# A change to a kernel

A Trainium2 kernel in Tile. Each change is traced through the code before it is run; then its result is given, and at the end why.

## The inputs

From the reference program:

~~~python
D_MODEL = 2048
BATCH = 1
SEQ = 1024
DEPTH = 2
GRID_W = 64
CTX_LEN = 256
HEAD_DIM = 128
HALF_DIM = HEAD_DIM // 2
AXIS_FREQS = HEAD_DIM // 4
ROPE_THETA = 10000.0
N_HEADS_A = 8
N_KV_A = 2
N_HEADS_B = 8
N_KV_B = 2
G_A = N_HEADS_A // N_KV_A
G_B = N_HEADS_B // N_KV_B
Q_BLOCK = 128
WINDOW = 128
BAND = Q_BLOCK + 2 * WINDOW
ATTN_SCALE = HEAD_DIM ** -0.5
NEG_INF = -1e30
Q_W = (N_HEADS_A + N_HEADS_B) * HEAD_DIM
KV_A_W = N_KV_A * HEAD_DIM
KV_B_W = N_KV_B * HEAD_DIM
KV_W = 2 * KV_A_W + 2 * KV_B_W
ATTN_WIDTH = Q_W
EVEN_IN = Q_W + KV_W + ATTN_WIDTH
POOL_WIDTH = D_MODEL
POOL_SIZES = (2, 4, 8, 16)
N_POOL_GROUPS = len(POOL_SIZES)
POOL_GROUP = POOL_WIDTH // N_POOL_GROUPS
ODD_IN = 2 * POOL_WIDTH
EPS = 1e-6
N_EVEN = (DEPTH + 1) // 2
N_ODD = DEPTH // 2
kernel_name = 'hybrid_dit_gqa_window_pool_prefix'
_drawn_inputs = setup_inputs
def setup_inputs(seed: int = 0) -> dict:
    key = jax.random.key(seed)
    ks = jax.random.split(key, 24)
    f32 = jnp.float32
    def nrm(k, shape, s):
        return jax.random.normal(k, shape, f32) * s
    return {
        'x': nrm(ks[0], (BATCH, SEQ, D_MODEL), 1.0),
        'c': nrm(ks[1], (BATCH, D_MODEL), 1.0),
        'ctx': nrm(ks[2], (BATCH, CTX_LEN, D_MODEL), 1.0),
        'c_ctx': nrm(ks[3], (D_MODEL,), 1.0),
        'ev_mod_w': nrm(ks[4], (N_EVEN, D_MODEL, 3 * D_MODEL), 0.5 * D_MODEL ** -0.5),
        'ev_mod_b': nrm(ks[5], (N_EVEN, 3 * D_MODEL), 0.02),
        'ev_pre_g': 1.0 + nrm(ks[6], (N_EVEN, D_MODEL), 0.05),
        'ev_post_g': 1.0 + nrm(ks[7], (N_EVEN, D_MODEL), 0.05),
        'ev_w_in': nrm(ks[8], (N_EVEN, D_MODEL, EVEN_IN), D_MODEL ** -0.5),
        'ev_q_norm': 1.0 + nrm(ks[9], (N_EVEN, HEAD_DIM), 0.05),
        'ev_k_norm': 1.0 + nrm(ks[10], (N_EVEN, HEAD_DIM), 0.05),
        'ev_sink': nrm(ks[11], (N_EVEN, N_HEADS_B), 0.5),
        'ev_w_out': nrm(ks[12], (N_EVEN, ATTN_WIDTH, D_MODEL), ATTN_WIDTH ** -0.5),
        'od_mod_w': nrm(ks[13], (N_ODD, D_MODEL, 3 * D_MODEL), 0.5 * D_MODEL ** -0.5),
        'od_mod_b': nrm(ks[14], (N_ODD, 3 * D_MODEL), 0.02),
        'od_pre_g': 1.0 + nrm(ks[15], (N_ODD, D_MODEL), 0.05),
        'od_post_g': 1.0 + nrm(ks[16], (N_ODD, D_MODEL), 0.05),
        'od_w_in': nrm(ks[17], (N_ODD, D_MODEL, ODD_IN), D_MODEL ** -0.5),
        'od_pool_w': nrm(ks[18], (N_ODD, N_POOL_GROUPS, POOL_GROUP, POOL_GROUP), POOL_GROUP ** -0.5),
        'od_pool_scale': 1.0 + nrm(ks[19], (N_ODD, POOL_WIDTH), 0.1),
        'od_w_out': nrm(ks[20], (N_ODD, POOL_WIDTH, D_MODEL), POOL_WIDTH ** -0.5),
    }
def setup_inputs(seed=0):
    import zlib
    import numpy as np
    out = dict(_drawn_inputs(seed))
    spreads = {}
    factors = {'ev_pre_g': 3.188,
     'ev_post_g': 3.586,
     'ev_q_norm': 8.0,
     'ev_k_norm': 8.0,
     'ev_sink': 64.0,
     'od_mod_b': 2.739,
     'od_pre_g': 2.758,
     'od_post_g': 3.972}
    for name, (base, spread) in spreads.items():
        noise = np.random.default_rng([zlib.crc32(name.encode()), seed]).standard_normal(out[name].shape)
        drawn = base * np.exp(spread * noise) if base else spread * noise
        out[name] = __import__('jax').numpy.asarray(drawn.astype(out[name].dtype))
    for name, factor in factors.items():
        out[name] = (out[name] * factor).astype(out[name].dtype)
    return out
~~~

## The kernel

This version passes the check below. Parts that the changes do not touch are left out, as marked.

~~~python
from contextlib import ExitStack
import numpy as np
import concourse.bass as bass
import concourse.tile as tile
from concourse import mybir
from concourse._compat import with_exitstack
F32 = mybir.dt.float32
F32R = mybir.dt.float32r
AF = mybir.ActivationFunctionType
ALU = mybir.AluOpType
AX = mybir.AxisListType
PSUM = bass.MemoryType.PSUM
P = 128
D = 2048
L = 1024
C = 256
KC = D // P
NH = 2
HL = L // NH
HD = 128
GRID_W = 64
EPS = 1e-6
SC = float(HD) ** -0.5
# ... lines 24 to 30 stand in the diff
    inv = np.float32(10000.0) ** (-np.arange(32, dtype=np.float32) / np.float32(32))
    ang = np.concatenate([row[:, None] * inv, col[:, None] * inv], axis=-1)
    cos, sin = np.cos(ang).T, np.sin(ang).T
    rope = np.stack([np.concatenate([cos, cos]), np.concatenate([sin, -sin])], axis=1)
    i, j = np.arange(P)[:, None], np.arange(P)[None, :]
    before, after, free = np.where(j >= i, 0.0, NEG), np.where(j <= i, 0.0, NEG), np.zeros((P, P))
    band = np.concatenate([before, free, free, free, before, free, after, free, free], axis=1)
    t = np.arange(L)
    edge = np.zeros((P, 4, 16))
    for g, w in enumerate(POOLS):
        n = np.clip(t + w // 2, 0, L) - np.clip(t - w // 2, 0, L)
        edge[:, g, :8] = w / n[:8]
        edge[:, g, 8:] = w / n[-8:]
    f = np.float32
    return {
        "ident": np.eye(P, dtype=f),
# ... lines 47 to 51 left out
def tile_backbone(ctx, tc, ins, out):
    nc = tc.nc
    x, ctx_in = ins["x"][0], ins["ctx"][0]
    const = ctx.enter_context(tc.tile_pool(name="const", bufs=1))
    def pool(stack, name, bufs=1, space=None, side=None):
        kw = {} if space is None else {"space": space}
        if side:
            kw["side"] = side
        return stack.enter_context(tc.tile_pool(name=name, bufs=bufs, reuse_waits="tile", **kw))
    def dram(shape, name):
        return tc.dram_tile(shape, F32, name=name)
    def f32(ap):
        return ap.bitcast(F32)
    load = nc.sync.dma_start
    store = nc.scalar.dma_start
    ident = const.tile([P, P], F32, name="ident")
    load(ident, ins["ident"])
    ones = const.tile([P, P], F32, name="ones")
# ... lines 70 to 72 left out
    pick = const.tile([P, 3], F32, name="pick")
# ... lines 74 to 79 left out
    sink = const.tile([P, 8], F32, name="sink")
    s0 = const.tile([P, KC, 2], F32, name="s0")
    b0 = const.tile([P, KC, 2], F32, name="b0")
# ... lines 83 to 87 left out
    EV_PRE, EV_B = v1[:, 32:48], v1[:, 48:80]
    OD_PRE, PSCALE, OD_B = v2[:, 0:16], v2[:, 16:32], v2[:, 32:64]
    QG, KG = v2[:, 64:65], v2[:, 65:66]
    hcd = [dram([P, 4, 2, C], f"hcd{j}") for j in range(4)]
    kd = [dram([P, 2, L + C], f"kd{j}") for j in range(4)]
    vd = [dram([P, 2, 10, P], f"vd{j}") for j in range(4)]
    qd = [[dram([P, 4, 4, 2, P], f"qd{g}_{n}") for n in range(NH)] for g in range(4)]
    zd = [[dram([P, 4, 4, P], f"zd{g}_{n}") for n in range(NH)] for g in range(4)]
    yd = [[dram([P, 4, 2, HL], f"yd{g}_{n}") for n in range(NH)] for g in range(4)]
    gpd = [[dram([1, 512], f"gpd{i}_{j}") for j in range(4)] for i in range(2)]
    x1d = [dram([P, D], f"x1d{t}") for t in range(8)]
    sd = [dram([P, HL], f"sd{m}") for m in range(4)]
    y1d = [[dram([P, 4, 2, HL], f"y1d{g}_{n}") for n in range(NH)] for g in range(4)]
    def split(dst_h, dst_l, src, hi="act", lo=None):
        if hi == "act":
            nc.scalar.copy(dst_h, src)
        else:
            nc.gpsimd.tensor_scalar(dst_h, src, 1.0, 1.0, op0=ALU.mult, op1=ALU.mult)
        (lo or nc.vector).tensor_tensor(dst_l, src, f32(dst_h), op=ALU.subtract)
    wp = pool(ctx, "w")
    def w_tiles(w, cols, kc=KC, hi="act"):
        nk = 1
        while 2 * nk * cols <= 1024 and 2 * nk <= kc:
            nk *= 2
        sub = max(1, WT // cols)
        for k0 in range(0, kc, nk):
            raw = wp.tile([P, 1024], F32, tag="wr", name="wr", bufs=2)
            raw = raw[:, : nk * cols]
            load(raw.rearrange("p (k m) -> p k m", k=nk), w[k0 * P : (k0 + nk) * P, :].rearrange("(k p) m -> p k m", p=P))
            for s in range(0, nk, sub):
                h = wp.tile([P, WT], F32R, tag="wh", name="wh", bufs=WB)[:, : sub * cols]
                l = wp.tile([P, WT], F32R, tag="wl", name="wl", bufs=WB)[:, : sub * cols]
# ... lines 120 to 129 stand in the diff
                            start=(k == 0 and i == 0), stop=(k == kc - 1 and i == 2),
                        )
    def newton(r, v, tp, n, tag):
        t = tp.tile([P, n], F32, tag=tag, name=tag, bufs=2)
        nc.scalar.activation(r, v, AF.Sqrt)
        nc.vector.reciprocal(r, r)
        nc.vector.tensor_tensor(t, r, r, op=ALU.mult)
        nc.vector.tensor_tensor(t, t, v, op=ALU.mult)
        nc.vector.tensor_scalar(t, t, -0.5, 1.5, op0=ALU.mult, op1=ALU.add)
        nc.vector.tensor_tensor(r, r, t, op=ALU.mult)
    def rstd_rows(r, ss, tp, n, tag):
        v = tp.tile([P, n], F32, tag=tag + "v", name=tag + "v", bufs=2)
        nc.vector.tensor_scalar(v, ss, 1.0 / D, EPS, op0=ALU.mult, op1=ALU.add)
        newton(r, v, tp, n, tag)
    with ExitStack() as st:
        actx = pool(st, "actx", 16)
        psg = pool(st, "psg0", 6, PSUM)
        psm = pool(st, "psm0", 2, PSUM)
        def mtile(name):
            return psm.tile([P, HL], F32, tag="m", name=name)
        s_p0 = st.enter_context(ExitStack())
        p0 = pool(s_p0, "p0", side="right")
        def columns(dst, parts):
            n = sum(k for _, k in parts)
            r = p0.tile([P, P], F32, tag="vr", name="vr")
            at = 0
            for ap, k in parts:
                load(r[at : at + k, :], ap.rearrange("(r p) -> r p", p=P))
                at += k
            t = mtile("vt")
# ... lines 160 to 165 left out
        with ExitStack() as s2:
            xp = pool(s2, "xp", 8)
            ssx = p0.tile([P, 8], F32, name="ssx")
            rx = p0.tile([P, 8], F32, name="rx")
            xt = []
            for t in range(8):
                a = xp.tile([P, D], F32, tag="x", name="x")
                load(a, x[t * P : (t + 1) * P, :])
                j = p0.tile([P, D], mybir.dt.bfloat16, tag="junk", name="junk")
                nc.scalar.activation(j, a, AF.Square, accum_out=ssx[:, t : t + 1])
                rstd_rows(rx[:, t : t + 1], ssx[:, t : t + 1], p0, 1, "nx")
                nc.vector.tensor_scalar(a, a, rx[:, t : t + 1], None, op0=ALU.mult)
                xt.append(a)
            xT = [actx.tile([P, NH, HL], F32, tag="a", name="xT") for _ in range(KC)]
            for n in range(NH):
                for k in range(KC):
                    t = mtile("tx")
                    for tb in range(4):
                        nc.tensor.transpose(t[:, tb * P : (tb + 1) * P], xt[4 * n + tb][:, k * P : (k + 1) * P], ident)
                    if k % 2:
                        nc.vector.tensor_copy(xT[k][:, n], t)
                    else:
                        nc.scalar.copy(xT[k][:, n], t)
        s_h = st.enter_context(ExitStack())
        acth = pool(s_h, "acth", 16)
        columns(v2, [
            (ins["od_pre_g"][0], 16), (ins["od_pool_scale"][0], 16), (ins["od_mod_b"][0][: 2 * D], 32),
            (ins["ev_q_norm"][0], 1), (ins["ev_k_norm"][0], 1),
        ])
        sink_r = p0.tile([1, 8], F32, name="sink_r")
        load(sink_r, ins["ev_sink"])
# ... lines 197 to 206 stand in the diff
                    for kk in range(2):
                        k, w = 2 * q + kk, raw[:, kk, :]
                        if k in on_pe:
                            nc.tensor.matmul(o[:2, :], lhsT=csil[:, k, :], rhs=w, start=k == on_pe[0], stop=False)
                        elif k == 0:
                            nc.vector.tensor_scalar(ac, w, csil[:, k, 0:1], None, op0=ALU.mult)
# ... lines 213 to 235 stand in the diff
                ws = []
                for n in range(NH):
                    w = p0.tile([P, HL], F32, tag="nw", name="nw", bufs=2)
                    nc.scalar.activation(w, xT[k][:, n], AF.Identity, bias=b0[:, k, 0:1], scale=s0[:, k, 0:1])
                    ws.append(w)
                hT[k] = [(acth if k < 8 else actx).tile([P, 2, HL], F32R, tag="a", name="h") for _ in range(NH)]
                for n in range(NH):
                    split(hT[k][n][:, 0], hT[k][n][:, 1], ws[n], "pool")
        w_in = ins["ev_w_in"][0]
        def project(c0, nm):
            outs = {(m, n): psg.tile([P, HL], F32, tag="g", name="g") for m in range(nm) for n in range(NH)}
            gemm(outs, w_tiles(w_in[:, c0 * P : (c0 + nm) * P], nm * P), lambda n, k, t: hT[k][n][:, t])
            return outs
        first = {(m, n): psg.tile([P, HL], F32, tag="g", name="g") for m in range(3) for n in range(NH)}
        tiles = w_tiles(w_in[:, : 3 * P], 3 * P)
        def first_part(j):
# ... lines 252 to 287 stand in the diff
        rope = ev.tile([P, 2, L], F32, name="rope_t")
        load(rope, ins["rope"])
        def etile(tag, bufs=1, dt=F32, shape=None):
            return ev.tile(shape or [P, HL], dt, tag=tag, name=tag, bufs=bufs)
        def rotated(src, n, g=None):
            a, t, r = etile("ra"), etile("rt"), etile("rr")
            cs, sn = (rope[:, i, n * HL : (n + 1) * HL] for i in range(2))
            for o, lo, i in ((a, 0, P), (t, 64, 0), (t, 0, 64)):
                if o is a:
                    os_, is_, tb = o, src, cs
                else:
                    os_, is_, tb = o[i : i + 64, :], src[lo : lo + 64, :], sn[lo : lo + 64, :]
                if g is None:
                    nc.vector.tensor_tensor(os_, is_, tb, op=ALU.mult)
                else:
                    gg = g if o is a else g[lo : lo + 64, :]
                    nc.vector.scalar_tensor_tensor(os_, is_, gg, tb, op0=ALU.mult, op1=ALU.mult)
            nc.gpsimd.tensor_tensor(r, a, t, op=ALU.add)
            return r
        def k_out(src, j, c0, w):
            o = etile("hl", 2, F32R, [P, 2, HL])
            split(o[:, 0, :w], o[:, 1, :w], src, lo=nc.gpsimd)
            store(kd[j][:, :, c0 : c0 + w], f32(o[:, :, :w]))
        def k_norm(g, w):
            sq = etile("sq")
            nc.scalar.activation(sq[:, :w], g[:, :w], AF.Square)
            ss = mtile("ks")
            nc.tensor.matmul(ss[:, :w], lhsT=ones, rhs=sq[:, :w], start=True, stop=True)
            r = etile("kr")
            nc.scalar.activation(r[:, :w], ss[:, :w], AF.Sqrt, bias=eps, scale=1.0 / HD)
            nc.vector.reciprocal(r[:, :w], r[:, :w])
            kn = etile("kn")
            nc.vector.scalar_tensor_tensor(kn[:, :w], g[:, :w], KG, r[:, :w], op0=ALU.mult, op1=ALU.mult)
            return kn
        def v_out(g, j, kb0, w):
            vt = etile("kn")
            nc.scalar.copy(vt[:, :w], g[:, :w])
            t = mtile("tv")
            for i in range(w // P):
                nc.tensor.transpose(t[:, i * P : (i + 1) * P], vt[:, i * P : (i + 1) * P], ident)
            o = etile("hl", 2, F32R, [P, 2, HL])
            nc.scalar.copy(o[:, 0, :w], t[:, :w])
# ... lines 330 to 335 stand in the diff
            for q in range(8):
                raw = etile("mraw", 2, F32, [P, 2, 512])
                load(raw, ins[layer + "_mod_w"][0][q * 256 : (q + 1) * 256, base : base + 512].rearrange("(k p) m -> p k m", p=P))
                for kk in range(2):
                    k = 2 * q + kk
                    if k == 0:
                        nc.vector.tensor_scalar(a, raw[:, kk, :], csil[:, k, 0:1], None, op0=ALU.mult)
                    else:
                        nc.vector.scalar_tensor_tensor(a, raw[:, kk, :], csil[:, k, 0:1], a, op0=ALU.mult, op1=ALU.add)
            o = mtile("mr")
            ks = slice(4 * j, 4 * j + 4)
            if kind == 2:
                r = etile("row", 1, F32, [1, 2, HL])
                load(r[:, 0], ins[layer + "_mod_b"][0:1, base : base + 512])
                load(r[:, 1], ins[layer + "_post_g"][0:1, j * 512 : (j + 1) * 512])
                nc.tensor.matmul(o[:1, :], lhsT=ones[:, 0:1], rhs=a, start=True, stop=True)
                nc.vector.tensor_tensor(r[:, 0], o[:1, :], r[:, 0], op=ALU.add)
                nc.vector.tensor_tensor(r[:, 0], r[:, 0], r[:, 1], op=ALU.mult)
                store(gpd[0 if layer == "ev" else 1][j], r[:, 0])
                return
            for i in range(4):
                nc.tensor.matmul(o[:, i : i + 1], lhsT=a[:, i * P : (i + 1) * P], rhs=ones[:, 0:1], start=True, stop=True)
            if kind == 0:
                nc.vector.tensor_tensor(b1[:, ks], o[:, :4], OD_B[:, ks], op=ALU.add)
            else:
                nc.vector.tensor_tensor(s1[:, ks], o[:, :4], OD_B[:, 16 + 4 * j : 20 + 4 * j], op=ALU.add)
                nc.vector.scalar_tensor_tensor(s1[:, ks], s1[:, ks], 1.0, OD_PRE[:, ks], op0=ALU.add, op1=ALU.mult)
        rest = [("ev", 2, j) for j in range(4)] + [("od", kind, j) for kind in range(3) for j in range(4)]
        def q_out(g, h, n):
            if h < 8:
                sq = etile("sq")
                nc.scalar.activation(sq, g, AF.Square)
                t = mtile("qs")
                for i in range(4):
                    nc.tensor.matmul(t[:, i : i + 1], lhsT=sq[:, i * P : (i + 1) * P], rhs=ones[:, 0:1], start=True, stop=True)
                nc.vector.tensor_copy(rq[:, h * 8 + n * 4 : h * 8 + n * 4 + 4], t[:, :4])
            r = rotated(g, n, QG if h < 8 else None)
            o = etile("hl", 2, F32R, [P, 2, HL])
            split(o[:, 0], o[:, 1], r, lo=nc.gpsimd)
            for t in range(2):
                store(qd[h // 4][n][:, :, h % 4, t, :], f32(o[:, t]).rearrange("p (b d) -> p b d", d=P))
        for (m, n), g in first.items():
            q_out(g, m, n)
# ... lines 379 to 384 stand in the diff
        nc.vector.tensor_scalar(nscq, scq, -SC, None, op0=ALU.mult)
        nc.vector.tensor_scalar(scq, scq, SC, None, op0=ALU.mult)
        kv = [("k", 0), ("v", 0), ("k", 2), ("v", 2)]
        for i, (kind, j0) in enumerate(kv):
            for (m, n), g in project(16 + 2 * i, 2).items():
                j = j0 + m
                if kind == "v":
                    v_out(g, j, 4 * n, HL)
                elif j < 2:
                    k_out(rotated(k_norm(g, HL), n), j, n * HL, HL)
                else:
                    k_out(rotated(g, n), j, n * HL, HL)
            mod_rest(*rest.pop(0))
        for m0 in range(0, 16, 2):
            for (m, n), g in project(24 + m0, 2).items():
                zt = etile("zt", 2)
                nc.scalar.activation(zt, g, AF.Silu)
                store(zd[(m0 + m) // 4][n][:, :, (m0 + m) % 4, :], zt.rearrange("p (b d) -> p b d", d=P))
# ... lines 403 to 405 left out
        hcp = pool(st, "hcp")
        hc = []
        for j in range(4):
            h = hcp.tile([P, 4, 2, C], F32R, name=f"hc{j}")
            load(f32(h), hcd[j])
            hc.append(h)
        for i, (kind, j0) in enumerate(kv):
            outs = {(m, 0): psg.tile([P, HL], F32, tag="g", name="gc")[:, :C] for m in range(2)}
            gemm(outs, w_tiles(w_in[:, (16 + 2 * i) * P : (18 + 2 * i) * P], 2 * P), lambda n, k, t: hc[k // 4][:, k % 4, t])
            for (m, _), g in outs.items():
                j = j0 + m
                if kind == "v":
                    v_out(g, j, 8, C)
                elif j < 2:
                    k_out(k_norm(g, C)[:, :C], j, L, C)
                else:
                    kn = etile("kn")
                    nc.scalar.copy(kn[:, :C], g)
                    k_out(kn[:, :C], j, L, C)
    s_act = ctx.enter_context(ExitStack())
    acta = pool(s_act, "acta", 16)
    def y_tiles(p, d, n):
        ys = []
        for k in range(KC):
            t = p.tile([P, 2, HL], F32R, tag="a", name="y")
            load(f32(t), d[k // 4][n][:, k % 4])
            ys.append(t)
        return ys
# ... lines 434 to 439 stand in the diff
        pso = pool(st, "pso", 1, PSUM)
        band = ap.tile([P, 9 * P], F32, name="band", bufs=1)
# ... lines 442 to 451 stand in the diff
                if dense:
                    pt = ap.tile([P, L + C], F32, tag="pa", name="pa", bufs=5)
                    if h % 2 == 0:
                        cs = psc.tile([P, 2, C], F32, tag="c", name="c")
                        for hh in range(2):
                            for i, (a, b) in enumerate(PASSES):
                                nc.tensor.matmul(cs[:, hh], lhsT=qt[:, h + hh, a], rhs=kt[:, b, L:], start=i == 0, stop=i == 2)
                    for i, (a, b) in enumerate(PASSES):
                        for c2 in range(2):
                            sl = slice(c2 * 512, (c2 + 1) * 512)
                            nc.tensor.matmul(s[:, sl], lhsT=qt[:, h, a], rhs=kt[:, b, sl], start=i == 0, stop=i == 2)
                    idx = (g * 4 + h) * 8 + n
                    nc.vector.reduce_max(l[:, 0:1], s, axis=AX.X)
# ... lines 465 to 472 stand in the diff
                    nb = (b_hi - b_lo) * P
                    used, hh = nb + C, (g - 2) * 4 + h
                    for i, (a, b) in enumerate(PASSES):
                        nc.tensor.matmul(s[:, 512 - nb : 512], lhsT=qt[:, h, a], rhs=kt[:, b, b_lo * P : b_hi * P], start=i == 0, stop=i == 2)
                    for i, (a, b) in enumerate(PASSES):
                        nc.tensor.matmul(s[:, 512 : 512 + C], lhsT=qt[:, h, a], rhs=kt[:, b, L:], start=i == 0, stop=i == 2)
                    m0 = (5 if n == 0 else 0 if n == 7 else 4) * P
                    nc.vector.tensor_tensor_reduce(
# ... lines 481 to 494 stand in the diff
            for i, kb in enumerate(blocks):
                t = pst.tile([P, 4 * P], F32, tag="t", name="t")
                for h in range(4):
# ... lines 498 to 514 stand in the diff
                units += [(pair, n), (pair + 2, n)]
# ... lines 516 to 525 stand in the diff
        for u, (g, n) in enumerate(units):
            cur, ahead = ahead, start(u + 1) if u + 1 < len(units) else None
            values(g, n, kvt[g][1], *cur)
# ... lines 529 to 535 stand in the diff
            gp = ev.tile([P, 512], F32, tag="gp", name="gp", bufs=1)
            load(gp, gps[cg].partition_broadcast(P))
            outs = [psg.tile([P, 512], F32, tag="g", name="g") for _ in range(4)]
            for k0, nk, wt in w_tiles(w[:, cg * 512 : (cg + 1) * 512], 512):
                for t in range(4):
                    for kk in range(nk):
                        k = k0 + kk
                        for i, (a, b) in enumerate(PASSES):
                            nc.tensor.matmul(
                                outs[t], lhsT=y[k][:, a, t * P : (t + 1) * P], rhs=wt[b][:, kk, :],
                                start=(k == 0 and i == 0), stop=(k == KC - 1 and i == 2),
                            )
# ... lines 548 to 557 stand in the diff
                    finish(4 * n + t, og[t], sm[:, 1:2])
        return og
# ... lines 560 to 583 stand in the diff
                    nc.tensor.transpose(t[:, tb * P : (tb + 1) * P], og[tb][k // 4][:, (k % 4) * P : (k % 4 + 1) * P], ident)
                w = ev.tile([P, HL], F32, tag="nw", name="nw", bufs=2)
                nc.scalar.activation(w, t, AF.Identity, bias=b1[:, k : k + 1], scale=s1[:, k : k + 1])
                hT[k][n] = (acta, actb)[n].tile([P, 2, HL], F32R, tag="a", name="h")
                split(hT[k][n][:, 0], hT[k][n][:, 1], w, "pool")
# ... lines 589 to 595 stand in the diff
        u = ev.tile([P, L + 2 * PAD], F32, name="u")
        nc.gpsimd.memset(u[:, :PAD], 0.0)
        nc.gpsimd.memset(u[:, PAD + L :], 0.0)
        def project1(c0, ns=(0, 1)):
            outs = {(m, n): psg.tile([P, HL], F32, tag="g", name="g") for m in range(2) for n in ns}
            gemm(outs, w_tiles(w_in1[:, c0 * P : (c0 + 2) * P], 2 * P), lambda n, k, t: hT[k][n][:, t])
            return outs
        def gate(g):
            zt = ev.tile([P, HL], F32, tag="zt", name="zt", bufs=2)
            nc.scalar.activation(zt, g, AF.Silu)
            return zt
        for m0 in (0, 2):
            for (m, n), g in project1(16 + m0, (0,)).items():
                store(sd[m0 + m], gate(g))
        def pooled(g, outs, m):
            w = POOLS[g]
            for n in range(NH):
                nc.scalar.copy(u[:, PAD + n * HL : PAD + (n + 1) * HL], outs[m, n])
            po = ev.tile([P, 2, L], F32R, tag="po", name="po", bufs=4)
            W = HL + 2 * PAD
            for n in range(NH):
                cur, lo = u[:, n * HL : n * HL + W], 0
                for step in range(g + 1):
                    d = 1 << step
                    nx = ev.tile([P, W], F32, tag=f"s{step % 2}", name="s")
                    eng = nc.gpsimd if step % 2 else nc.vector
                    eng.tensor_tensor(nx[:, lo + d :], cur[:, lo + d :], cur[:, lo : W - d], op=ALU.add)
                    cur, lo = nx, lo + d
                off = PAD + w // 2 - 1
                at = off if n == 0 else off + HL - 8
                nc.vector.tensor_tensor(cur[:, at : at + 8], cur[:, at : at + 8], edge[:, g * 16 + 8 * n : g * 16 + 8 * n + 8], op=ALU.mult)
                cur = cur[:, off : off + HL]
                nc.vector.scalar_tensor_tensor(cur, cur, 1.0 / w, u[:, PAD + n * HL : PAD + (n + 1) * HL], op0=ALU.mult, op1=ALU.subtract)
                sl = slice(n * HL, (n + 1) * HL)
                split(po[:, 0, sl], po[:, 1, sl], cur)
            return po
        for g in range(4):
# ... lines 633 to 636 left out
            for c2 in range(2):
# ... lines 638 to 641 left out
                    gs[m, n] = p
                mx = {(m, n): psg.tile([P, HL], F32, tag="g", name="mx") for m in range(2) for n in range(NH)}
                gemm(mx, w_tiles(ins["od_pool_w"][0][g][:, cc * P : (cc + 2) * P], 2 * P, 4), lambda n, k, t: po[k][:, t, n * HL : (n + 1) * HL], 4)
                for (m, n), p in mx.items():
                    if (m, n) in gs:
                        zt = gate(gs[m, n])
                    else:
                        zt = ev.tile([P, HL], F32, tag="zt", name="zt", bufs=2)
                        load(zt, sd[cc + m])
                    nc.vector.scalar_tensor_tensor(zt, p, PSCALE[:, 4 * g + cc + m : 4 * g + cc + m + 1], zt, op0=ALU.mult, op1=ALU.mult)
                    yt = ev.tile([P, 2, HL], F32R, tag="yt", name="yt")
                    split(yt[:, 0], yt[:, 1], zt)
# ... lines 654 to 670 stand in the diff
]
def kernel(**inputs):
    import concourse.bacc as bacc
    from concourse.bass_utils import run_bass_kernel_spmd
    nc = bacc.Bacc("TRN2", target_bir_lowering=False, num_devices=1)
    arrays, aps = {}, {}
    given = {name: inputs[name] for name in _INS} | _constants()
    for name, a in given.items():
        a = np.ascontiguousarray(a)
        arrays[f"in_{name}_dram"] = a
        aps[name] = nc.dram_tensor(f"in_{name}_dram", a.shape, mybir.dt.from_np(a.dtype), kind="ExternalInput").ap()
    out = nc.dram_tensor("out_0_dram", (1, L, D), F32, kind="ExternalOutput").ap()
# ... lines 683 to 686 left out
~~~

## The check

Each version is built for the chip and then run in the instruction-level simulator with its race detector on. The run must end, and the outputs must be finite and agree with the reference within bounds. A version can fail by a data race, a semaphore race, a deadlock, NaN or inf, wrong values, a read of memory that it has not written, or a refusal by the build. The simulator fills memory that was never written with NaN and refuses most reads of bytes that still belong to an earlier tile. Tile gives a tile its slot at its first write; tiles of one tag take their slots in the order in which the code first writes them, while other ready work may be reordered; a deadlock over slots is found when the kernel is built.

## Change 1, to the kernel above

~~~diff
--- before.py
+++ after.py
@@ -24,7 +24,7 @@
 NEG = -1e30
 POOLS = (2, 4, 8, 16)
 PASSES = ((0, 0), (0, 1), (1, 0))
-WT, WB = 512, 5
+WT, WB = 512, 4
 def _constants():
     row = np.repeat(np.arange(L // GRID_W), GRID_W).astype(np.float32)
     col = np.tile(np.arange(GRID_W), L // GRID_W).astype(np.float32)
@@ -120,10 +120,10 @@
                 split(h, l, raw[:, s * cols : (s + sub) * cols], hi)
                 yield k0 + s, sub, [t.rearrange("p (k m) -> p k m", k=sub) for t in (h, l)]
     def gemm(outs, tiles, rhs, kc=KC):
-        for k0, nk, w in tiles:
+        for part in tiles:
+            group = part if isinstance(part, list) else [part]
             for (m, n), o in outs.items():
-                for kk in range(nk):
-                    k = k0 + kk
+                for k, kk, w in [(k0 + kk, kk, w) for k0, nk, w in group for kk in range(nk)]:
                     for i, (a, b) in enumerate(PASSES):
                         nc.tensor.matmul(
                             o, lhsT=w[a][:, kk, m * P : (m + 1) * P], rhs=rhs(n, k, b),
@@ -197,10 +197,11 @@
         on_pe = (2, 5, 8, 11, 14)
         def modulation(j):
             ks = slice(4 * j, 4 * j + 4)
+            later = []
             for kind, base in ((1, D), (0, 0)):
                 o = mtile("mo")
-                ac = p0.tile([P, 512], F32, tag="mac", name="mac", bufs=1)
-                ax = p0.tile([P, 512], F32, tag="max", name="max", bufs=1)
+                ac = p0.tile([P, 512], F32, tag="mac", name="mac", bufs=2)
+                ax = p0.tile([P, 512], F32, tag="max", name="max", bufs=2)
                 for q in range(8):
                     raw = p0.tile([P, 2, 512], F32, tag="mraw", name="mraw", bufs=4)
                     load(raw, ins["ev_mod_w"][0][q * 256 : (q + 1) * 256, base + j * 512 : base + (j + 1) * 512].rearrange("(k p) m -> p k m", p=P))
@@ -213,23 +214,31 @@
                             nc.scalar.activation(ax, w, AF.Copy, scale=csil[:, k, 1:2])
                         else:
                             nc.vector.scalar_tensor_tensor(ac, w, csil[:, k, 0:1], ac, op0=ALU.mult, op1=ALU.add)
-                            pr = p0.tile([P, 512], F32, tag="mpr", name="mpr", bufs=2)
+                            pr = p0.tile([P, 512], F32, tag="mpr", name="mpr", bufs=3)
                             nc.scalar.activation(pr, w, AF.Copy, scale=csil[:, k, 1:2])
                             nc.gpsimd.tensor_tensor(ax, ax, pr, op=ALU.add)
-                nc.tensor.matmul(o[:2, :], lhsT=pick[:, 1:3], rhs=ac, start=False, stop=False)
-                nc.tensor.matmul(o[:2, :], lhsT=pick[:, 0:2], rhs=ax, start=False, stop=True)
+                nc.tensor.matmul(o[:2, :], lhsT=pick[:, 1:3], rhs=ac, start=False, stop=True)
                 row = p0.tile([2, 512], F32, tag="row", name="row", bufs=1)
                 nc.scalar.copy(row, o[:2, :])
                 t = mtile("mt")
                 for i in range(4):
                     nc.tensor.transpose(t[:, 2 * i : 2 * i + 2], row[:, i * P : (i + 1) * P], ident[:2, :2])
                 tv = t[:, :8].rearrange("p (k i) -> p i k", i=2)
+                dst, bias = (s0, EV_B[:, 16 + 4 * j : 20 + 4 * j]) if kind else (b0, EV_B[:, ks])
                 for i in range(2):
-                    if kind:
-                        nc.vector.tensor_tensor(s0[:, ks, i], tv[:, i], EV_B[:, 16 + 4 * j : 20 + 4 * j], op=ALU.add)
-                        nc.vector.scalar_tensor_tensor(s0[:, ks, i], s0[:, ks, i], 1.0, EV_PRE[:, ks], op0=ALU.add, op1=ALU.mult)
-                    else:
-                        nc.vector.tensor_tensor(b0[:, ks, i], tv[:, i], EV_B[:, ks], op=ALU.add)
+                    nc.vector.tensor_tensor(dst[:, ks, i], tv[:, i], bias, op=ALU.add)
+                if kind:
+                    nc.vector.scalar_tensor_tensor(s0[:, ks, 0], s0[:, ks, 0], 1.0, EV_PRE[:, ks], op0=ALU.add, op1=ALU.mult)
+                later.append((dst, ax))
+            def rest_of_context():
+                for dst, ax in later:
+                    t = mtile("mx")
+                    for i in range(4):
+                        nc.tensor.matmul(t[:, i : i + 1], lhsT=ax[:, i * P : (i + 1) * P], rhs=ones[:, 0:1], start=True, stop=True)
+                    nc.vector.tensor_tensor(dst[:, ks, 1], dst[:, ks, 1], t[:, :4], op=ALU.add)
+                    if dst is s0:
+                        nc.vector.scalar_tensor_tensor(s0[:, ks, 1], s0[:, ks, 1], 1.0, EV_PRE[:, ks], op0=ALU.add, op1=ALU.mult)
+            return rest_of_context
         hT = [None] * KC
         def modulated(j):
             for k in range(4 * j, 4 * j + 4):
@@ -252,36 +261,19 @@
             part = []
             while sum(nk for _, nk, _ in part) < 4:
                 part.append(next(tiles))
-            gemm(first, part, lambda n, k, t: hT[k][n][:, t])
-        modulation(0)
+            gemm(first, [part], lambda n, k, t: hT[k][n][:, t])
+        later = modulation(0)
         for j in range(4):
             modulated(j)
+            now = later
             if j < 3:
-                modulation(j + 1)
+                later = modulation(j + 1)
             first_part(j)
+            now()
         t = mtile("st")
         nc.tensor.matmul(t[:, :8], lhsT=ones[0:1, :], rhs=sink_r, start=True, stop=True)
         nc.vector.tensor_copy(sink, t[:, :8])
         nc.vector.tensor_scalar(nsink, t[:, :8], -1.0, None, op0=ALU.mult)
-        for tb in range(2):
-            a = p0.tile([P, D], F32, tag="ct", name="ct")
-            load(a, ctx_in[tb * P : (tb + 1) * P, :])
-            sr = p0.tile([P, 2], F32, tag="sr", name="sr", bufs=2)
-            j = p0.tile([P, D], mybir.dt.bfloat16, tag="junk", name="junk")
-            nc.scalar.activation(j, a, AF.Square, accum_out=sr[:, 0:1])
-            rstd_rows(sr[:, 1:2], sr[:, 0:1], p0, 1, "nx")
-            nc.vector.tensor_scalar(a, a, sr[:, 1:2], None, op0=ALU.mult)
-            for j in range(4):
-                t = mtile("tc")
-                w = p0.tile([P, 4, P], F32, tag="cw", name="cw")
-                for kk in range(4):
-                    k = 4 * j + kk
-                    nc.tensor.transpose(t[:, kk * P : (kk + 1) * P], a[:, k * P : (k + 1) * P], ident)
-                    nc.scalar.activation(w[:, kk], t[:, kk * P : (kk + 1) * P], AF.Identity, bias=b0[:, k, 1:2], scale=s0[:, k, 1:2])
-                o = p0.tile([P, 2, 4, P], F32R, tag="co", name="co")
-                split(o[:, 0], o[:, 1], w, "pool")
-                for i in range(2):
-                    store(hcd[j][:, :, i, tb * P : (tb + 1) * P], f32(o[:, i]))
         s_p0.close()
         s_ev = st.enter_context(ExitStack())
         ev = pool(s_ev, "ev0", side="right")
@@ -330,6 +322,29 @@
             nc.vector.tensor_tensor(o[:, 1, :w], t[:, :w], f32(o[:, 0, :w]), op=ALU.subtract)
             for i in range(2):
                 store(vd[j][:, i, kb0 : kb0 + w // P, :], f32(o[:, i, :w]).rearrange("p (b d) -> p b d", d=P))
+        def context(tb):
+            rows_ = ctx_in[tb * P : (tb + 1) * P, :]
+            sr = etile("sr", 2, F32, [P, 6])
+            for j in range(4):
+                a = etile("ct", 2)
+                load(a, rows_[:, j * 512 : (j + 1) * 512])
+                nc.scalar.activation(etile("sq"), a, AF.Square, accum_out=sr[:, j : j + 1])
+            nc.vector.reduce_sum(sr[:, 4:5], sr[:, 0:4], axis=AX.X)
+            rstd_rows(sr[:, 5:6], sr[:, 4:5], ev, 1, "nx")
+            for j in range(4):
+                a = etile("ct", 2)
+                load(a, rows_[:, j * 512 : (j + 1) * 512])
+                nc.vector.tensor_scalar(a, a, sr[:, 5:6], None, op0=ALU.mult)
+                t = mtile("tc")
+                w = etile("kn")
+                for kk in range(4):
+                    k, sl = 4 * j + kk, slice(kk * P, (kk + 1) * P)
+                    nc.tensor.transpose(t[:, sl], a[:, sl], ident)
+                    nc.scalar.activation(w[:, sl], t[:, sl], AF.Identity, bias=b0[:, k, 1:2], scale=s0[:, k, 1:2])
+                o = etile("hl", 2, F32R, [P, 2, HL])
+                split(o[:, 0], o[:, 1], w, "pool")
+                for i in range(2):
+                    store(hcd[j][:, :, i, tb * P : (tb + 1) * P], f32(o[:, i]).rearrange("p (k q) -> p k q", q=P))
         def mod_rest(layer, kind, j):
             base = kind * D + j * 512
             a = etile("macc")
@@ -379,6 +394,8 @@
         for h0 in range(3, 16, 2):
             for (m, n), g in project(h0, min(2, 16 - h0)).items():
                 q_out(g, h0 + m, n)
+            if h0 in (5, 7):
+                context((h0 - 5) // 2)
             mod_rest(*rest.pop(0))
         nc.vector.tensor_scalar(rq, rq, 1.0 / HD, EPS, op0=ALU.mult, op1=ALU.add)
         newton(scq, rq, ev, 64, "nq")
@@ -434,6 +451,7 @@
     ys = [None, None]
     with ExitStack() as st:
         ap = pool(st, "attn")
+        kvp = pool(st, "attnkv")
         pss = pool(st, "pss", 2, PSUM)
         psc = pool(st, "psc", 1, PSUM)
         pst = pool(st, "pst", 2, PSUM)
@@ -442,10 +460,11 @@
         load(band, ins["band"])
         def scores(g, n, kt):
             dense = g < 2
-            qt = ap.tile([P, 4, 2, P], F32R, tag="qt", name="qt", bufs=2)
+            qt = kvp.tile([P, 4, 2, P], F32R, tag="qt", name="qt", bufs=2)
             load(f32(qt), qd[g][n // 4][:, n % 4])
             b_lo, b_hi = max(n - 1, 0), min(n + 2, 8)
             ps = []
+            ls = ap.tile([P, 2, 4], F32, tag="ls", name="ls", bufs=3)
             for h in range(4):
                 s = pss.tile([P, 1024], F32, tag="s", name="s")
                 l = ap.tile([P, 4], F32, tag="l", name="l", bufs=12)
@@ -465,8 +484,8 @@
                     nc.vector.reduce_max(l[:, 1:2], cs[:, h % 2], axis=AX.X)
                     nc.vector.tensor_scalar(l[:, 0:1], l[:, 0:1], l[:, 1:2], nscq[:, idx : idx + 1], op0=ALU.max, op1=ALU.mult)
                     sc = scq[:, idx : idx + 1]
-                    nc.scalar.activation(pt[:, :L], s, AF.Exp, bias=l[:, 0:1], scale=sc, accum_out=l[:, 2:3])
-                    nc.scalar.activation(pt[:, L:], cs[:, h % 2], AF.Exp, bias=l[:, 0:1], scale=sc, accum_out=l[:, 3:4])
+                    nc.scalar.activation(pt[:, :L], s, AF.Exp, bias=l[:, 0:1], scale=sc, accum_out=ls[:, 0, h : h + 1])
+                    nc.scalar.activation(pt[:, L:], cs[:, h % 2], AF.Exp, bias=l[:, 0:1], scale=sc, accum_out=ls[:, 1, h : h + 1])
                     used = L + C
                 else:
                     pt = ap.tile([P, 5 * P], F32, tag="pb", name="pb", bufs=5)
@@ -481,14 +500,13 @@
                         pt[:, :used], s[:, 512 - nb : 512 + C], band[:, m0 : m0 + used], 1.0, -3e38, op0=ALU.add, op1=ALU.max, accum_out=l[:, 0:1]
                     )
                     nc.vector.tensor_scalar(l[:, 0:1], l[:, 0:1], -SC, nsink[:, hh : hh + 1], op0=ALU.mult, op1=ALU.min)
-                    nc.scalar.activation(pt[:, :used], pt[:, :used], AF.Exp, bias=l[:, 0:1], scale=SC, accum_out=l[:, 2:3])
-                    nc.scalar.activation(l[:, 3:4], sink[:, hh : hh + 1], AF.Exp, bias=l[:, 0:1], scale=1.0)
-                nc.vector.tensor_tensor(l[:, 2:3], l[:, 2:3], l[:, 3:4], op=ALU.add)
-                nc.vector.reciprocal(l[:, 2:3], l[:, 2:3])
-                nc.gpsimd.tensor_scalar(pt[:, :used], pt[:, :used], l[:, 2:3], 1.0, op0=ALU.mult, op1=ALU.mult)
+                    nc.scalar.activation(pt[:, :used], pt[:, :used], AF.Exp, bias=l[:, 0:1], scale=SC, accum_out=ls[:, 0, h : h + 1])
+                    nc.scalar.activation(ls[:, 1, h : h + 1], sink[:, hh : hh + 1], AF.Exp, bias=l[:, 0:1], scale=1.0)
                 ps.append(pt)
-            return ps, (list(range(8)) if dense else list(range(b_lo, b_hi))) + [8, 9]
-        def values(g, n, vt, ps, blocks):
+            nc.vector.tensor_tensor(ls[:, 0], ls[:, 0], ls[:, 1], op=ALU.add)
+            nc.vector.reciprocal(ls[:, 0], ls[:, 0])
+            return ps, ls, (list(range(8)) if dense else list(range(b_lo, b_hi))) + [8, 9]
+        def values(g, n, vt, ps, ls, blocks):
             zt = ap.tile([P, 4, P], F32, tag="zt", name="zt", bufs=2)
             load(zt, zd[g][n // 4][:, n % 4])
             o = pso.tile([P, 4 * P], F32, tag="o", name="o")
@@ -498,17 +516,21 @@
                     nc.tensor.transpose(t[:, h * P : (h + 1) * P], ps[h][:, i * P : (i + 1) * P], ident)
                 tr = ap.tile([P, 4 * P], F32, tag="tr", name="tr", bufs=2)
                 nc.scalar.copy(tr, t)
-                th = ap.tile([P, 4 * P], F32R, tag="th", name="th", bufs=2)
-                tl = ap.tile([P, 4 * P], F32R, tag="tl", name="tl", bufs=2)
+                th = ap.tile([P, 4 * P], F32R, tag="th", name="th", bufs=3)
+                tl = ap.tile([P, 4 * P], F32R, tag="tl", name="tl", bufs=3)
                 split(th, tl, tr, "pool")
                 for jj, (a, b) in enumerate(((0, th), (1, th), (0, tl))):
                     nc.tensor.matmul(o, lhsT=vt[:, a, kb], rhs=b, start=(i == 0 and jj == 0), stop=(i == len(blocks) - 1 and jj == 2))
+            t = pst.tile([P, 4 * P], F32, tag="t", name="tl")
+            for h in range(4):
+                nc.tensor.transpose(t[:, h * P : (h + 1) * P], ls[:, 0, h : h + 1].to_broadcast([P, P]), ident)
+            nc.vector.tensor_tensor(zt, t.rearrange("p (h q) -> p h q", q=P), zt, op=ALU.mult)
             y = ap.tile([P, 4 * P], F32, tag="y", name="y", bufs=1)
             nc.vector.tensor_tensor(y, o, zt.rearrange("p h q -> p (h q)"), op=ALU.mult)
             yo = ap.tile([P, 2, 4 * P], F32R, tag="yo", name="yo", bufs=1)
             split(yo[:, 0], yo[:, 1], y, "pool")
             for t in range(2):
-                nc.gpsimd.dma_start(yd[g][n // 4][:, :, t, (n % 4) * P : (n % 4 + 1) * P], f32(yo[:, t]).rearrange("p (h q) -> p h q", q=P))
+                load(yd[g][n // 4][:, :, t, (n % 4) * P : (n % 4 + 1) * P], f32(yo[:, t]).rearrange("p (h q) -> p h q", q=P))
         units, kvt = [], {}
         for pair in range(2):
             for n in range(8):
@@ -516,10 +538,12 @@
         def start(u):
             g, n = units[u]
             if n == 0:
-                kt = ap.tile([P, 2, L + C], F32R, tag="kt", name="kt", bufs=2)
-                load(f32(kt), kd[g])
-                vt = ap.tile([P, 2, 10, P], F32R, tag="vt", name="vt", bufs=2)
-                load(f32(vt), vd[g])
+                kt = kvp.tile([P, 2, L + C], F32R, tag="kt", name="kt", bufs=2)
+                load(f32(kt[:, :, :L]), kd[g][:, :, :L])
+                load(f32(kt[:, :, L:]), kd[g][:, :, L:])
+                vt = kvp.tile([P, 2, 10, P], F32R, tag="vt", name="vt", bufs=2)
+                load(f32(vt[:, :, :8]), vd[g][:, :, :8])
+                load(f32(vt[:, :, 8:]), vd[g][:, :, 8:])
                 kvt[g] = kt, vt
             return scores(g, n, kvt[g][0])
         ahead = start(0)
@@ -529,7 +553,9 @@
             if (g, n) == (3, 3):
                 ys[0] = y_tiles(acta, yd, 0)
     actb = pool(s_act, "actb", 16)
-    def out_proj(ev, psg, w, y, gps, n, finish):
+    psg = pool(ctx, "psg1", 6, PSUM)
+    pst = pool(ctx, "pst1", 2, PSUM)
+    def out_proj(ev, w, y, gps, n, finish):
         ss = ev.tile([P, 4, 4], F32, tag="ss", name="ss", bufs=2)
         og = [[None] * 4 for _ in range(4)]
         for cg in range(4):
@@ -548,10 +574,11 @@
             for t in range(4):
                 o = ev.tile([P, 512], F32, tag="og", name="og", bufs=18)
                 nc.vector.tensor_tensor(o, outs[t], gp, op=ALU.mult)
-                j = ev.tile([P, 512], F32, tag="junk", name="junk", bufs=1)
+                j = ev.tile([P, 512], mybir.dt.bfloat16, tag="junk", name="junk", bufs=1)
                 nc.scalar.activation(j, outs[t], AF.Square, accum_out=ss[:, t, cg : cg + 1])
                 og[t][cg] = o
-                if cg == 3:
+            if cg == 3:
+                for t in range(4):
                     sm = ev.tile([P, 2], F32, tag="sm", name="sm", bufs=4)
                     nc.vector.reduce_sum(sm[:, 0:1], ss[:, t], axis=AX.X)
                     rstd_rows(sm[:, 1:2], sm[:, 0:1], ev, 1, "no")
@@ -560,24 +587,22 @@
     hT = [[None] * NH for _ in range(KC)]
     with ExitStack() as st:
         ev = pool(st, "ev1")
-        psg = pool(st, "psg1", 6, PSUM)
-        pst = pool(st, "pst1", 2, PSUM)
         ys[1] = y_tiles(actb, yd, 1)
         def add_norm(t, og, r):
             s2 = ev.tile([P, 6], F32, tag="s2", name="s2", bufs=4)
             for cg in range(4):
-                xr = ev.tile([P, 512], F32, tag="xr", name="xr", bufs=2)
+                xr = ev.tile([P, 512], F32, tag="xr", name="xr", bufs=4)
                 load(xr, x[t * P : (t + 1) * P, cg * 512 : (cg + 1) * 512])
                 nc.vector.scalar_tensor_tensor(og[cg], og[cg], r, xr, op0=ALU.mult, op1=ALU.add)
                 store(x1d[t][:, cg * 512 : (cg + 1) * 512], og[cg])
-                j = ev.tile([P, 512], F32, tag="junk", name="junk", bufs=1)
+                j = ev.tile([P, 512], mybir.dt.bfloat16, tag="junk", name="junk", bufs=1)
                 nc.scalar.activation(j, og[cg], AF.Square, accum_out=s2[:, cg : cg + 1])
             nc.vector.reduce_sum(s2[:, 4:5], s2[:, 0:4], axis=AX.X)
             rstd_rows(s2[:, 5:6], s2[:, 4:5], ev, 1, "no")
             for cg in range(4):
                 nc.gpsimd.tensor_scalar(og[cg], og[cg], s2[:, 5:6], 1.0, op0=ALU.mult, op1=ALU.mult)
         for n in range(NH):
-            og = out_proj(ev, psg, ins["ev_w_out"][0], ys[n], gpd[0], n, add_norm)
+            og = out_proj(ev, ins["ev_w_out"][0], ys[n], gpd[0], n, add_norm)
             for k in range(KC):
                 t = pst.tile([P, HL], F32, tag="t", name="t")
                 for tb in range(4):
@@ -589,7 +614,6 @@
     w_in1 = ins["od_w_in"][0]
     with ExitStack() as st:
         ev = pool(st, "ev2")
-        psg = pool(st, "psg2", 8, PSUM)
         edge = ev.tile([P, 64], F32, name="edge")
         load(edge, ins["edge"])
         PAD = 16
@@ -654,17 +678,16 @@
                     store(y1d[g][n][:, cc + m], f32(yt))
     with ExitStack() as st:
         ev = pool(st, "ev3")
-        psg = pool(st, "psg3", 8, PSUM)
         ys = [y_tiles(acta, y1d, 0), y_tiles(actb, y1d, 1)]
         def add_out(t, og, r):
             for cg in range(4):
                 sl = slice(cg * 512, (cg + 1) * 512)
-                xr = ev.tile([P, 512], F32, tag="xr", name="xr", bufs=2)
+                xr = ev.tile([P, 512], F32, tag="xr", name="xr", bufs=4)
                 load(xr, x1d[t][:, sl])
                 nc.vector.scalar_tensor_tensor(og[cg], og[cg], r, xr, op0=ALU.mult, op1=ALU.add)
                 store(out[0][t * P : (t + 1) * P, sl], og[cg])
         for n in range(NH):
-            out_proj(ev, psg, ins["od_w_out"][0], ys[n], gpd[1], n, add_out)
+            out_proj(ev, ins["od_w_out"][0], ys[n], gpd[1], n, add_out)
 _INS = [
     "x", "c", "ctx", "c_ctx", "ev_mod_w", "ev_mod_b", "ev_pre_g", "ev_post_g", "ev_w_in", "ev_q_norm", "ev_k_norm",
     "ev_sink", "ev_w_out", "od_mod_w", "od_mod_b", "od_pre_g", "od_post_g", "od_w_in", "od_pool_w", "od_pool_scale", "od_w_out",
~~~

### Trace

1. The hunks in order:
 - `WB` goes from 5 to 4, so tags `wh` and `wl` have four slots.
 - `gemm` accepts a list of parts as one group and runs outputs outermost.
 - `modulation` changes `mac` and `max` to 2 buffers and `mpr` to 3. It drops the `pick[:, 0:2]` matmul on `ax`, and returns `rest_of_context`, which reads `ax` later through an `mx` tile of PSUM tag `m`.
 - The driver calls `now()` after the next `modulation` and `first_part`. The context block moves out of `p0` into `context(tb)` in `ev`.
 - `q_out` trips with h0 of 5 and 7 call `context`.
 - Attention gets pool `kvp` and tag `ls`; normalisation moves from `pt` to `zt`; `th` and `tl` have 3 buffers; `kt` and `vt` loads are split; `yd` stores go to the sync queue.
 - PSUM pools `psg1` (6) and `pst1` (2) become shared by the later phases. `junk` is bf16, `xr` has 4 buffers, and the `finish` loop is regrouped.

2. Does four-deep `wh` starve `first_part`? With cols = 384, `while 2 * nk * cols <= 1024` gives 768 at nk = 1, then 1536, so nk = 2. `sub = max(1, 512 // 384)` is 1. `while sum(nk ...) < 4` pulls four parts, that is four `wh` and four `wl` tiles, which fills 4 slots exactly. All four splits precede the matmuls that read them. The next part waits for those matmuls, which need nothing from the next part. This closes.

3. Do ordinary `gemm` callers still unpack? `w_tiles` yields a tuple, so `isinstance(part, list)` is false and it is wrapped; `first_part` passes `[part]`, a list in a list. The first matmul per output is k = 0, i = 0 and the last is k = 15, i = 2, in rising k. The accumulation flags stay right.

4. Is the primary `mo` sum complete? `ac` now closes the group with `stop=True` through `pick[:, 1:3]`, while the on-PE ks give both rows. The `ax` share of the context column is added by `rest_of_context` to `dst[:, ks, 1]`. Each `mx` column is a separate matmul with `start=True`; the Trainium skill's page on PSUM says such a start clears the bank's bits and not its data, so the earlier columns survive. The arithmetic closes.

5. How long does each `ax` live? Tag `max` has 2 slots. `modulation(0)` takes two tiles: A0 for kind 1 and A1 for kind 0. `later.append((dst, ax))` keeps both, and the last read is `lhsT=ax[:, i * P : (i + 1) * P]` inside `now()`. So both slots stay held until `now()` has run.

6. Where does `now()` stand? For j = 0 the code runs `modulated(0)`, `now = later`, `later = modulation(j + 1)`, `first_part(0)`, `now()`. So `modulation(1)` is written before `now()`, and it needs a third `max` tile, A2, whose first write is `nc.scalar.activation(ax, w, AF.Copy, scale=csil[:, k, 1:2])` at k = 0. Both slots belong to A0 and A1. A2 waits for the release of A0, hence for the `mx` matmuls of `modulation(0)`.

7. Could those `mx` matmuls be pulled ahead, since other ready work may be reordered? They read A0 and `ones`, which are ready. They also need their PSUM tile, `t = mtile("mx")`, tag `m` of pool `psm0`, 2 slots. Tiles of a tag are first written in code order. Ahead of that `mx` in the code stand `mo`, `mt`, `mo`, `mt` of `modulation(1)`. So `mx` can only be written after `modulation(1)` has first written its last `mt`.

8. Can `modulation(1)` reach its `mt` without A2? `mt` transposes `row`, copied from `o` after the matmul on `ac`. `mo` also takes on-PE k = 2, 5, 8, 11, 14. The weights come from `raw`, tag `mraw`, 4 slots, one per q with k = 2q and 2q + 1.
 - q = 0 holds k = 0 and 1. Its k = 0 half is read by the write of A2, so this raw cannot be released.
 - q = 1 holds k = 2 (on PE) and k = 3, which feeds `pr` by a scalar activation and then `ax` by the gpsimd add. With 3 `mpr` slots a few `pr` copies could run ahead: k = 1, 3 and 4. The adds into `ax` all wait on A2, so the fourth `pr`, k = 6 at q = 3, waits too.
 - Raws for q = 1 and q = 2 (k = 4 and the on-PE k = 5) can at best be freed, giving slots to q = 4 and q = 5. q = 0 and q = 3 stay held.
 - q = 4 holds k = 8 (on PE) and k = 9, whose `pr` is blocked; q = 5 holds k = 10 and 11 with k = 10 blocked. All four raw slots are then held by q = 0, 3, 4 and 5. q = 6 and q = 7 can never load.

 So k = 14 never reaches the PE, and `ac` never gets k = 12, 13 and 15.

9. Following the loop: `mx` of `now()` waits for `mt` of `modulation(1)`; `mt` waits for `mo`; `mo` waits for raw q = 7; that waits for raw q = 0; that waits for A2; A2 waits for A0's slot; A0's slot waits for the `mx` matmuls. Every edge is a slot, data or tag-order edge. Issue order on an engine is not even needed.

10. Correction to a possible escape: might `mac` or `row` break the cycle? `mac` with 2 buffers is consumed inside its own kind, and `row` likewise, so they release normally; neither offers `max` a slot. `first_part(0)` uses tag `g` and does not touch `max`. In the old code `ax` was consumed by the `pick[:, 0:2]` matmul within its own kind, so one buffer was enough there. Now two modulations overlap, and four `ax` tiles would be live at once against two slots.

11. Remaining places, briefly.
 - `context` uses `hl`, `kn`, `sq`, `ct`, each read before reuse; `hcd` is stored before the later `load(f32(h), hcd[j])`.
 - s0 and b0 context columns are complete after the fourth `now()`, before `context(0)`.
 - `ls` is written per head in both rows before the add and reciprocal. `zt` multiplies one PSUM operand by SBUF, and `y` likewise takes only `o` from PSUM, as VectorE permits.
 - `psg1` and `psm`-style `pst1` total 8 banks, opened after the attention stack closes. The pooling code's full use of tag `g` sits partly in left-out lines; when four `gs` and four `mx` meet six slots, `gate` frees `gs` tiles without needing `mx`, so no cycle shows there.

12. Weighing: the only fault found is the cycle on tag `max`, met at `modulation(1)` on every schedule, since two slots are held for a reader ordered behind the third tile's own work. Slot cycles are found at build time, so the forecast is a deadlock before any value is computed.

Verdict before the run: it deadlocks (chance of passing: 4 in 100).

### Result

The version deadlocked.

~~~text
DeadlockException: Deadlock detected!
Tile max_711 (needed by I-715, InstActivation from kernel.py::214) is waiting for a slot of tag 'max' (without tag= or offset=, a tile's tag is its name) of pool 'p0' (bufs=2); all of that tag's slots are held by max_518, max_595.
Tile mpr_737 (needed by I-738, InstActivation from kernel.py::218) is waiting for a slot of tag 'mpr' (without tag= or offset=, a tile's tag is its name) of pool 'p0' (bufs=3); all of that tag's slots are held by mpr_717, mpr_724, mpr_730.
Tile mraw_758 (needed by I-759, InstDMACopy from kernel.py::207) is waiting for a slot of tag 'mraw' (without tag= or offset=, a tile's tag is its name) of pool 'p0' (bufs=4); all of that tag's slots are held by mraw_712, mraw_734, mraw_744, mraw_751.
Tile wr_1603 (needed by I-1604, InstDMACopy from kernel.py::116) is waiting for a slot of tag 'wr' (without tag= or offset=, a tile's tag is its name) of pool 'w' (bufs=2); all of that tag's slots are held by wr_1458, wr_1468.
Tile wh_1460 (needed by I-1462, InstTensorCopy from kernel.py::103) is waiting for a slot of tag 'wh' (without tag= or offset=, a tile's tag is its name) of pool 'w' (bufs=4); all of that tag's slots are held by wh_1162, wh_1166, wh_1172, wh_1176.
If the tiles on a line above must be live at the same time, raise bufs= for their tag or give some of them another tag.
  line 706, in kernel: with tile.TileContext(nc) as tc:
~~~

## Trying a fix

Steps 5 to 9 found this cycle: `max_711` is the tile A2, while `max_518` and `max_595` are A0 and A1. The `mraw` and `mpr` lines match step 8. The change's `bufs=2` must become 4, because two modulations overlap before `now()`.

~~~diff
--- before.py
+++ after.py
@@ -202,5 +202,5 @@
                 o = mtile("mo")
                 ac = p0.tile([P, 512], F32, tag="mac", name="mac", bufs=2)
-                ax = p0.tile([P, 512], F32, tag="max", name="max", bufs=2)
+                ax = p0.tile([P, 512], F32, tag="max", name="max", bufs=4)
                 for q in range(8):
                     raw = p0.tile([P, 2, 512], F32, tag="mraw", name="mraw", bufs=4)
~~~

Before each `now()` at most two modulations hold `ax`, two tiles each, so four slots suffice; the fifth tile reuses A0's slot, whose readers are written earlier. Two more tiles cost 4 KiB per partition, but moving `ct`, `cw` and `co` out of `p0` freed 14 KiB against 6 KiB added by the change, and `WB` gave back 4 KiB. The waiting `wh` and `wr` tiles should clear. The remaining risk is an untested later phase, such as attention's broadcast transpose. Chance of passing: 83 in 100.

The patched version passed the check.

The run confirms that four `max` slots break the cycle and that the later phases pass the check; the patched version was not run on a chip. The patch cures the fault and adds no order: `now()` stays behind `modulation(j + 1)` and `first_part(j)`. It gives up 4 KiB per partition in `p0` while that pool is open. The printed code shows no other place with this slip. No hunk of the change was tested alone.

## Why change 1 failed

A slot of a tag is free only after the last use of its tile. When all of the tag's slots are held for such a use, each such use needs a tile whose tag has earlier tiles in code order, and those can be written only after the waiting tile, the wait closes on itself. Here the earlier `mo` and `mt` tiles depend on A2 through the `mraw` slots. The rule comes from the settled conditions of the check, and the message names the holders. Before the change the `pick[:, 0:2]` matmul read `ax` inside its own kind, so one slot was enough.

On a chip. The build stops while the instructions are being ordered, so no program exists and nothing reaches a chip.

The trace in hindsight. Steps 5 to 9 decided it, and they hold. Step 10's count of four live `ax` tiles gives the number of slots that the patched version needs. Two side remarks are loose without bearing on the result: step 3's last k of 15 does not hold for the `mx` gemm of the pooling code, which passes `kc` = 4 and ends at k = 3, and step 11's "each read before reuse" does not hold for the `sq` tile of `context`, which is written and never read. Step 11's remark on the pooling slots rested on left-out lines. The patched version passed with the `context`, `ls`, `kt` and PSUM-pool changes in place, which settles those doubts for the check.

To carry over. When a change defers the last read of a tile into a closure called later, count the tiles of its tag live up to that call against `bufs`. Then check whether the deferred reader also needs a tag, such as a PSUM tag, whose earlier tiles belong to the work that is waiting.
